# A change to a kernel

A Trainium2 kernel in raw Bass. Each change is traced through the code before it is run; then its result is given, and at the end why.

## The inputs

From the reference program:

~~~python
D_MODEL = 1024
BATCH = 1
SEQ = 256
DEPTH = 2
N_A_LAYERS = DEPTH // 2
N_B_LAYERS = DEPTH - N_A_LAYERS
D_FF = 2816
CHUNK = 128
GMLP_HALF = 2 * D_MODEL
GMLP_GROUPS = 16
GMLP_GROUP_DIM = GMLP_HALF // GMLP_GROUPS
N_HEADS = 8
QK_NOPE = 128
QK_ROPE = 64
V_DIM = 128
KV_RANK = 256
Q_RANK = 512
Q_BLOCK = 128
ROPE_THETA = 10000.0
RMS_EPS = 1e-6
LN_EPS = 1e-5
NEG_INF = -1e30
DEPTH_2 = 1
RET_HEADS = 4
RET_DK = 64
RET_DV = 128
RET_QK = RET_HEADS * RET_DK
RET_V = RET_HEADS * RET_DV
FOX_HEADS = 8
FOX_DH = 64
FOX_W = FOX_HEADS * FOX_DH
D_FF_2 = -(-8 * D_MODEL // (3 * 256)) * 256
ROPE_BASE = 10000.0
EPS = 1e-6
IN_SIZES = (RET_QK, RET_QK, RET_V, RET_V, FOX_W, FOX_W, FOX_W, FOX_HEADS, D_MODEL, D_MODEL)
IN_COLS = sum(IN_SIZES)
_drawn_inputs = setup_inputs
def setup_inputs(seed=0):
    out = dict(first_inputs(seed))
    for name, value in second_inputs(seed + 1).items():
        if name != "x":
            out[name + "_2"] = value
    return out
def setup_inputs(seed=0):
    import zlib
    import numpy as np
    out = dict(_drawn_inputs(seed))
    spreads = {}
    factors = {'ffn_post_g': 3.545,
     'mix_pre_g': 2.775,
     'gmlp_ln_g': 6.568,
     'gmlp_ln_b': 6.641,
     'gmlp_b_s': 4.179,
     'kv_norm_g': 4.416,
     'kv_a_norm_g': 4.601,
     'mla_q_norm_g': 8.0,
     'g_mix_2': 6.411,
     'g_ret_norm_2': 8.0,
     'g_fox_q_2': 8.0,
     'g_fox_k_2': 8.0,
     'g_ffn_2': 7.154}
    for name, (base, spread) in spreads.items():
        noise = np.random.default_rng([zlib.crc32(name.encode()), seed]).standard_normal(out[name].shape)
        drawn = base * np.exp(spread * noise) if base else spread * noise
        out[name] = __import__('jax').numpy.asarray(drawn.astype(out[name].dtype))
    for name, factor in factors.items():
        out[name] = (out[name] * factor).astype(out[name].dtype)
    return out
~~~

## The kernel

This version passes the check below. Parts that the changes do not touch are left out, as marked.

~~~python
from contextlib import ExitStack
import math
import numpy as np
import concourse.bass as bass
from concourse import mybir
ALU = mybir.AluOpType
ACT = mybir.ActivationFunctionType
AX_X = mybir.AxisListType.X
F32 = mybir.dt.float32
F32R = mybir.dt.float32r
I32 = mybir.dt.int32
P = 128
BANK = 512
SLOTS = 6
UNIT = 1024
# ... lines 16 to 36 left out
    half = rope // 2
# ... lines 38 to 47 left out
def build(nc, a, out):
    S, D = a["x"].shape[1:]
    TT = S // P
    KC = D // P
    F = a["ffn_w_gate"].shape[-1]
    FT = 256
    NF = F // FT
    HALF = a["gmlp_ln_g"].shape[-1]
    GROUPS = a["gmlp_w_s"].shape[1]
    GD = HALF // GROUPS
    R_KV = a["kv_a_norm_g"].shape[0]
    R_Q = a["mla_q_norm_g"].shape[1]
    ROPE = a["w_dkv"].shape[1] - R_KV
# ... lines 61 to 73 left out
    with ctx:
# ... lines 75 to 77 left out
        def sem(name):
            if name not in sems:
                sems[name] = ctx.enter_context(nc.semaphore(name))
            return sems[name]
# ... lines 82 to 84 left out
        kthi = sb("kthi", [P, 16, S], F32R)
        ktlo = sb("ktlo", [P, 16, S], F32R)
        hthi = sb("hthi", [P, 2, S], F32R)
        htlo = sb("htlo", [P, 2, S], F32R)
# ... lines 89 to 91 left out
        hid = sb("hid", [P, TT, FT])
        ident = sb("ident", [P, P])
        mask = sb("mask", [P, 3 * P])
        gcol = sb("gcol", [P, P])
        half_neg = sb("half_neg", [P, 40])
# ... lines 97 to 101 left out
        ps = ctx.enter_context(nc.psum_tensor("ps", [P, 8, BANK], F32))
        def view(at, *dims):
            n = math.prod(dims)
            v = arena[:, at:at + n]
            names = "abcd"[:len(dims)]
            if len(dims) == 1:
                return v
            return v.rearrange(f"p ({' '.join(names)}) -> p {' '.join(names)}", **dict(zip(names[1:], dims[1:])))
# ... lines 110 to 143 left out
        f_high_low = whi[:, 4, 0:16 * KC].rearrange("p (c n) -> p c n", n=16)
        cos2, sin2 = sb("cos2", [P, TT, RH]), sb("sin2", [P, TT, RH])
# ... lines 146 to 151 stand in the diff
        for names, ap in (
            (("ffn00", "ffn01", "ffn10", "ffn11"), a["ffn_pre_g"].rearrange("l f (c p) -> (l f c) p", p=P)),
            (("mix0", "mix1"), a["mix_pre_g"].rearrange("l (c p) -> (l c) p", p=P)),
# ... lines 155 to 170 left out
        def st(name, n=1):
            if name not in cols:
                cols[name] = (at[0], n)
                at[0] += n
                assert at[0] <= 400
            c, n = cols[name]
            return stat[:, c:c + n]
# ... lines 178 to 183 left out
        def pre(k, t):
            root(f"pre_{k}{t}", 1.0 / D, RMS_EPS)
        def post(k, t, by):
            root(f"post_{k}{t}", 1.0, RMS_EPS / by ** 2, signals=2, halves=2)
            square_scale[f"post_{k}{t}"] = 1.0 / math.sqrt(D) / by
        def after_ffn(k, following):
            post(k, 0, 0.5); post(k, 1, 0.5); pre(following, 0); pre(following, 1)
# ... lines 191 to 217 left out
        slot_used = [sem(f"slot_used{i}") for i in range(SLOTS)]
# ... lines 219 to 234 left out
        def _(sp):
            use = [0] * SLOTS
            def take(s):
                use[s] += 1
                return use[s] - 1
            def load(s, n, first, second):
                if not (isinstance(n, int) and n == 0):
                    sp.wait_ge(lo_done[s], n)
                for dst, src in (first, second):
                    sp.dma_start(dst, src).then_inc(raw_in[s], 16)
# ... lines 245 to 249 left out
            def rows(s, n, w, c):
                wc = w[:, bass.ds(c, 1), :].rearrange("p c n -> p (c n)")
                load(s, n, (raw[:, s, 0:512], wc[:, 0:512]), (raw[:, s, 512:1024], wc[:, 512:1024]))
            def chunked(w):
                return w.rearrange("(c p) n -> p c n", p=P)
            def ffn_first(w_gate, w_up):
# ... lines 256 to 261 stand in the diff
                    rows(4 + f, take(4 + f), down, f)
                for s in range(4):
                    gate_up(s, take(s), gate, up, FT)
                ahead, behind = [n - 1 for n in use[:4]], [n - 1 for n in use[4:]]
                parts = len(between) + 1
                for part in range(parts):
                    with sp.Fori(1 + part * (NF - 2) // parts, 1 + (part + 1) * (NF - 2) // parts) as j:
                        for s in range(4):
                            gate_up(s, j + ahead[s], gate, up, j * FT + FT)
                        for f in range(2):
                            rows(4 + f, j + behind[f], down, j * 2 + f)
                    if part < len(between):
# ... lines 274 to 283 stand in the diff
            def tile512(s, n, w, col):
                load(s, n, (pair(s)[:, 0, :], w[:, 2 * s, bass.ds(col, BANK)]),
                     (pair(s)[:, 1, :], w[:, 2 * s + 1, bass.ds(col, BANK)]))
            def wide(w, col0, tiles):
                base = list(use)
# ... lines 289 to 300 left out
            sp.dma_start(ident[:], a["c_ident"]).then_inc(sem("ident_in"), 16)
            r, n, ap = gain_rows[0]
            sp.dma_start(grow[r:r + n, :], ap).then_inc(sem("early_in"), 16)
            sp.dma_start(freq, a["c_freq"]).then_inc(sem("pos_in"), 16)
            with nc.allow_non_contiguous_dma(reason="256 positions"):
                sp.dma_start(pos_i[:], a["positions"][0].rearrange("(t p) -> p t", p=P)).then_inc(sem("pos_in"), 16)
            sp.dma_start(h[:, 0, :], tokens(0)).then_inc(sem("x_in0"), 16)
            ffn_first(a["ffn_w_gate"][0, 0], a["ffn_w_up"][0, 0])
            sp.dma_start(h[:, 1, :], tokens(1)).then_inc(sem("x_in1"), 16)
            posts = [0]
            def load_post(g):
                k = posts[0]
                if k >= 2:
                    sp.wait_ge(sem("h_new"), 4 * (k - 1))
                sp.dma_start(gpost[:, k % 2, :], g.partition_broadcast(P)).then_inc(sem(f"gpost_in{k % 2}"), 16)
                posts[0] += 1
            def load_ws(half):
                sp.wait_ge(sem("gcol_ready"), 2)
                sp.wait_ge(sem("rope_ready"), 1)
                g = slice(half * GROUPS // 2, (half + 1) * GROUPS // 2)
                sp.dma_start(ws_sb[:, g, :], a["gmlp_w_s"][0, g].rearrange("g t c -> t g c")).then_inc(sem("ws_in"), 16)
            def load_constants():
                sp.dma_start(mask[:], a["c_mask"]).then_inc(sem("mask_in"), 16)
                sp.dma_start(cos2[:], a["c_cos"].rearrange("(t p) d -> p t d", p=P)).then_inc(sem("rope2_in"), 16)
                sp.dma_start(sin2[:], a["c_sin"].rearrange("(t p) d -> p t d", p=P)).then_inc(sem("rope2_in"), 16)
                sp.dma_start(bfor[:], a["b_forget_2"][0].partition_broadcast(P)).then_inc(sem("bfor_in"), 16)
            def load_ln(dst, src, half):
                cut = slice(half * HALF // 2, (half + 1) * HALF // 2)
# ... lines 329 to 399 left out
            for t in range(TT):
                for half in range(2):
                    sp.wait_ge(sem("h_new"), 29 + 2 * t + half)
                    cut = slice(half * BANK, (half + 1) * BANK)
# ... lines 404 to 435 left out
        def _(act):
            use = [0] * SLOTS
            seen = {}
            own = [0]
            def count(name, by=1):
                seen[name] = seen.get(name, 0) + by
                return seen[name]
            def high(s, n, gain=None, width=None, each=None):
                act.wait_ge(raw_in[s], n * 32 + 32)
                if not (isinstance(n, int) and n == 0):
                    act.wait_ge(slot_used[s], n)
                if gain is not None:
                    for c in range(2):
                        cut, k = slice(c * BANK, c * BANK + (width or BANK)), gain_col[gain] + 2 * s + c
# ... lines 450 to 455 left out
            def take(s):
                use[s] += 1
                return use[s] - 1
            def highs(slots, gain=None, width=None):
                for s in slots:
                    high(s, take(s), gain, width)
            def following(gain=None, width=None):
                return lambda s: high(s, take(s), gain, width)
# ... lines 464 to 466 left out
            def tile0():
                act.wait_ge(sem("tile0_done"), count("tile0_done"))
            def ffn_first(name, pre):
                more = following(name)
                act.wait_ge(*rooted(pre + "0"))
                tile0()
                gated_tile(0, pre)
                for s in range(3):
                    more(s)
                act.wait_ge(*rooted(pre + "1"))
                act.wait_ge(slot_used[3], use[3])
                gated_tile(1, pre)
                more(3)
            def ffn_rest(name, pre, then=None):
                base, b = [n - 1 for n in use], seen.get("hid_full", 0)
                def turned_hidden(j):
                    act.wait_ge(sem("hid_full"), j + (b + 1))
# ... lines 484 to 491 stand in the diff
                        high(s, j + base[s], name)
                    act.wait_ge(slot_used[3], j + base[3])
                    for t in range(TT):
                        gated_tile(t, pre)
                    high(3, j + base[3], name)
                    for s in (4, 5):
                        high(s, j + base[s])
# ... lines 499 to 520 stand in the diff
                if sum_before[name]:
                    act.wait_ge(sem("sum_ready"), sum_before[name])
                nc.scalar.activation(sq_out[:, t, 0:src.shape[-1]] if part is None
                                     else sq_out[:, t, part * BANK:(part + 1) * BANK], src, ACT.Square,
                                     scale=square_scale.get(name, 1.0), accum_out=st("s_" + name)[:, part or 0:(part or 0) + 1]).then_inc(sem("sum_ready"), 1)
            def acc_squares(name, t, half):
                if half == 0:
                    act.wait_ge(sem("acc_half"), count("acc_half"))
                squares(ps[:, 2 * t + half, :], f"{name}{t}", t, half)
            def h_squares(name, t):
                count("h_new", 2)
                act.wait_ge(sem("h_new"), seen["h_new"])
                squares(h[:, t, :], f"{name}{t}", t, None)
            def flip_high(t, bank, at=0):
# ... lines 535 to 549 stand in the diff
                h_squares(pre, 1)
            def after_rows(post, pre, done, then):
                then(0)
                then(1)
                if not post:
                    count("tile0_done")
# ... lines 556 to 562 left out
                if post:
                    acc_squares(post, 1, 0)
                flip_high(0, 7, 4)
                if post:
# ... lines 567 to 572 stand in the diff
            def wide(pairs, gain, root, func, dst, then, opening, between=None):
                base = list(use)
                def tile(i, par, more, first=False):
# ... lines 576 to 586 left out
                    act.wait_ge(slot_used[3], i * 2 + (base[3] + par))
# ... lines 588 to 612 left out
            highs([0, 1, 2, 3], "ffn00")
            act.wait_ge(sem("x_in1"), 16)
# ... lines 615 to 628 stand in the diff
                    nc.scalar.copy(wst[:, 4 * r:4 * r + 4, :].rearrange("p g t -> p (g t)"), ps[:, r, :]
                                   ).then_inc(sem("wst_ready"), 1)
            wide(4, "mix0", "pre_mix0", ACT.Gelu_apprx_tanh, lambda t, c: vu[:, t, bass.ds(c, BANK)], following(), True,
                 spatial_weights)
            highs([4, 5])
            for r in range(GROUPS // 2):
                act.wait_ge(sem("flip_full"), count("flip_full"))
                nc.scalar.copy(kthi[:, 2 * r:2 * r + 2, :].rearrange("p c n -> p (c n)"), ps[:, 6 + r % 2, :]
                               ).then_inc(sem("flip_high"), 1)
                if r >= 2 and r < 7:
# ... lines 639 to 648 stand in the diff
            def ckv_out(t):
                act.wait_ge(*rooted(f"pre_kv{t}"))
                nc.scalar.activation(ckv[:, t, :], ps[:, 4 + t, 0:R_KV + ROPE], ACT.Copy,
# ... lines 652 to 664 left out
            nc.scalar.copy(kthi[:, 8:10, :].rearrange("p c n -> p (c n)"), ps[:, 6, :]).then_inc(sem("flip_high"), 1)
            act.wait_ge(sem("krt_full"), 1)
            nc.scalar.copy(krt, ps[:, 7, 0:S]).then_inc(sem("krt_ready"), 1)
            act.wait_ge(*gate_up_done)
            for t in range(TT):
                gated_tile(t, "pre_kv")
# ... lines 671 to 674 left out
            for half in range(2):
                for b in range(2):
                    act.wait_ge(sem("knt_full"), 2 * half + b + 1)
                    nc.scalar.copy(knt[:, 4 * half + 2 * b:4 * half + 2 * b + 2, :].rearrange("p c n -> p (c n)"),
                                   ps[:, 4 + b, :]).then_inc(sem("knt_ready"), 1)
                if half == 0:
# ... lines 681 to 688 stand in the diff
                act.wait_ge(*rooted(f"pre_mix1{t}"))
# ... lines 690 to 709 left out
            def queries_out(half):
                act.wait_ge(slot_used[UQ[4 * half + 3]], q_uses[half])
# ... lines 712 to 738 left out
            def outputs_high(i):
                act.wait_ge(sem("flip_full"), count("flip_full"))
                nc.scalar.copy(kthi[:, i:i + 2, :].rearrange("p c n -> p (c n)"), ps[:, 7, :]
                               ).then_inc(sem("flip_high"), 1)
            def between_heads(i):
# ... lines 744 to 750 left out
                if i == H - 1:
                    highs(WO[6:8])
            exponentials("mla", MLA_SCALE, p_sb, pt_sb, lambda i, t: st(f"mla_sum{i % 2}", TT)[:, t:t + 1], between_heads)
# ... lines 754 to 763 stand in the diff
                           ).then_inc(hi_done[4], 1)
            take(4)
            f_done = latest(4)
# ... lines 767 to 770 left out
            def mix2_half(n, t):
                if t:
                    act.wait_ge(*latest(3))
# ... lines 774 to 778 left out
            mix2_out(0, 0, ACT.Silu).then_inc(sem("mix_read"), 1)
# ... lines 780 to 782 left out
            act.wait_ge(*latest(3))
            mix2_out(0, 1, ACT.Silu).then_inc(sem("mix_read"), 1)
            more(3)
            for n in range(1, 4):
# ... lines 787 to 793 left out
                act.wait_ge(*latest(3))
# ... lines 795 to 844 left out
                               ).then_inc(sem("flip_high"), 1)
# ... lines 846 to 887 left out
            count("tile0_done")
            flip_high(0, 4)
            flip_high(0, 5, 4)
            flip_high(1, 6)
            flip_high(1, 7, 4)
# ... lines 893 to 900 stand in the diff
            use = [0] * SLOTS
            seen = {}
            own = [0]
            def count(name, by=1):
                seen[name] = seen.get(name, 0) + by
                return seen[name]
# ... lines 907 to 911 left out
            def f32(x):
                return x.bitcast(F32)
            def low(s, n, gain=None, width=None, each=None):
                dve.wait_ge(hi_done[s], n + 1)
                if gain is not None:
                    for c in range(2):
                        cut, k = slice(c * BANK, c * BANK + (width or BANK)), gain_col[gain] + 2 * s + c
# ... lines 919 to 928 left out
            def take(s):
                use[s] += 1
                return use[s] - 1
            def lows(slots, gain=None, width=None):
                for s in slots:
                    low(s, take(s), gain, width)
            def following(gain=None, width=None):
                return lambda s: low(s, take(s), gain, width)
            def gated_tile(t, pre, n):
                dve.wait_ge(sem("silu_done"), n)
                nc.vector.scalar_tensor_tensor(out=hid[:, t, :], in0=ps[:, 4 + t, FT:2 * FT], scalar=st(f"r_{pre}{t}"),
                                               in1=hid[:, t, :], op0=ALU.mult, op1=ALU.mult
                                               ).then_inc(sem("hid_ready"), 1)
            def ffn_first(name, pre):
                more = following(name)
                count("tile0_done")
                gated_tile(0, pre, count("silu_done"))
                for s in range(3):
                    more(s)
                gated_tile(1, pre, count("silu_done"))
                more(3)
            def ffn_rest(name, pre, then=None):
                base, b, b_ht = [n - 1 for n in use], seen["silu_done"] - 2, seen.get("ht_high", 0)
                def turned_hidden(j):
                    dve.wait_ge(sem("ht_high"), j + (b_ht + 1))
                    nc.vector.tensor_tensor(htlo[:].rearrange("p c n -> p (c n)"), ps[:, 6, :],
                                            f32(hthi[:]).rearrange("p c n -> p (c n)"), ALU.subtract
                                            ).then_inc(sem("ht_low"), 1)
# ... lines 957 to 964 stand in the diff
                        low(s, j + base[s], name)
                    for t in range(TT):
                        gated_tile(t, pre, j * 2 + (b + t + 1))
                    low(3, j + base[3], name)
                    for s in (4, 5):
                        low(s, j + base[s])
                    turned_hidden(j)
# ... lines 972 to 991 stand in the diff
                return slot_used[s], use[s]
            def acc_gained(post, k, t, half):
                dve.wait_ge(*sums(f"{post}{t}", half + 1))
                if t == 0 and half == 0:
                    dve.wait_ge(sem(f"gpost_in{k % 2}"), 16 * (k // 2 + 1))
                cut = slice(half * BANK, (half + 1) * BANK)
                mark(nc.vector.tensor_tensor(fg[:, t, cut], ps[:, 2 * t + half, :], gpost[:, k % 2, cut], ALU.mult))
            def renew(name, t):
                dve.wait_ge(*rooted(f"{name}{t}"))
                settle()
                for half in range(2):
                    cut = slice(half * BANK, (half + 1) * BANK)
                    nc.vector.scalar_tensor_tensor(out=h[:, t, cut], in0=fg[:, t, cut], scalar=st(f"r_{name}{t}"),
                                                   in1=h[:, t, cut], op0=ALU.mult, op1=ALU.add).then_inc(sem("h_new"), 1)
            def tile0():
                dve.wait_ge(sem("tile0_done"), count("tile0_done"))
            def flip_low(t, bank, at=0):
                dve.wait_ge(sem("flip_high"), count("flip_high"))
                cut = slice(t * P, (t + 1) * P)
                nc.vector.tensor_tensor(ktlo[:, at:at + 4, cut], ps[:, bank, :].rearrange("p (c n) -> p c n", c=4),
                                        f32(kthi[:, at:at + 4, cut]), ALU.subtract).then_inc(sem("kt_ready"), 1)
            def flip_low_pair(c, bank):
                dve.wait_ge(sem("flip_high"), count("flip_high"))
# ... lines 1015 to 1027 stand in the diff
                flip_low(1, 6)
                flip_low(1, 7, 4)
            def after_rows(post, k, done, then):
                def renewed(t):
                    if post:
                        renew(post, t)
                    else:
                        for half in range(2):
                            cut = slice(half * BANK, (half + 1) * BANK)
# ... lines 1037 to 1041 left out
                    count("tile0_done")
# ... lines 1043 to 1054 left out
                else:
                    dve.wait_ge(*done)
# ... lines 1057 to 1059 left out
            def wide(pairs, gain, then):
                base = list(use)
# ... lines 1062 to 1113 left out
            flip_low(0, 6)
            flip_low(0, 7, 4)
# ... lines 1116 to 1127 stand in the diff
            for k in range(2 * V_TILES):
                if k + 1 < 2 * V_TILES:
                    lows([0, 1, 2, 3], "mix0")
# ... lines 1131 to 1144 left out
                if V_TILES <= k < V_TILES + TT:
                    t = k - V_TILES
                    nc.vector.tensor_scalar(v_sb[:, t, :], v_sb[:, t, :], mv[:, t, 0:1], st("r_ln")[:, t:t + 1],
                                            ALU.subtract, ALU.mult).then_inc(sem("v_normed"), 1)
# ... lines 1149 to 1159 left out
            for r in range(GROUPS // 2):
# ... lines 1161 to 1163 left out
                if r == 0:
                    lows([4, 5])
                if r >= 2 and r < 7:
# ... lines 1167 to 1176 stand in the diff
            count("tile0_done")
            for s in range(3):
# ... lines 1179 to 1200 left out
                gated_tile(t, "pre_kv", count("silu_done"))
# ... lines 1202 to 1206 left out
            for half in range(2):
                dve.wait_ge(*v_done[half])
                nc.vector.tensor_copy(v_mla[:, :, half * 512:(half + 1) * 512], ps[:, 6:8, :]).then_inc(sem("v_read"), 1)
                if half == 0:
# ... lines 1211 to 1218 stand in the diff
            uq_low(1)
            count("tile0_done")
# ... lines 1221 to 1284 left out
                                                      op0=ALU.mult, op1=ALU.add)
            softmax("mla", MLA_SCALE, p_sb, mla_mask, between_heads)
# ... lines 1287 to 1296 stand in the diff
            nc.vector.tensor_tensor(f_raw, f_raw, gcol[:, k:k + KC].unsqueeze(2).to_broadcast([P, KC, 8]), ALU.mult
                                    ).then_inc(sem("f_gained"), 1)
# ... lines 1299 to 1301 left out
            count("tile0_done")
# ... lines 1303 to 1461 left out
            flip_low(1, 7, 4)
            lows(OUT2[4:6])
# ... lines 1464 to 1475 stand in the diff
        @block.tensor
        def _(pe):
            use = [0] * SLOTS
            seen = {}
            def count(name, by=1):
                seen[name] = seen.get(name, 0) + by
                return seen[name]
            def product(dst, lhs, rhs, first, last):
                nc.tensor.matmul(dst, lhs[0], rhs[0], start=first, stop=False)
                nc.tensor.matmul(dst, lhs[0], rhs[1], start=False, stop=False)
                return nc.tensor.matmul(dst, lhs[1], rhs[0], start=False, stop=last)
            def kt(c, t=None):
                cut = slice(0, S) if t is None else slice(t * P, t * P + P)
                return kthi[:, c, cut], ktlo[:, c, cut]
            def ht(c, t):
                return hthi[:, c, t * P:t * P + P], htlo[:, c, t * P:t * P + P]
            def slot(s, cut):
                return cut(whi[:, s, :]), cut(wlo[:, s, :])
            def made(s, n):
                pe.wait_ge(lo_done[s], n + 1)
            def take(s):
                use[s] += 1
                return use[s] - 1
# ... lines 1499 to 1508 left out
            def flip_h(k, t):
                def renewed(b):
                    if k:
                        pe.wait_ge(sem("h_new"), 4 * (k - 1) + 2 * t + b + 1)
                    elif b == 0:
                        pe.wait_ge(sem(f"x_in{t}"), 16)
                flip(t, lambda c, t: h[:, t, c * P:(c + 1) * P], ready=renewed)
# ... lines 1516 to 1524 left out
            def opening(k, n_of, width=BANK):
                base = seen["kt_ready"] - 2
                for t in range(TT):
# ... lines 1528 to 1539 left out
                    if t == 0:
                        ins.then_inc(sem("tile0_done"), 1)
# ... lines 1542 to 1548 left out
            def row_unit(slots, c, last):
# ... lines 1550 to 1553 left out
                ins.then_inc(slot_used[s], 1)
            def end_rows(slots, chunks, k):
                tail = range(chunks - 4, chunks)
                for t in range(TT):
                    for c in tail[:2]:
# ... lines 1559 to 1561 left out
                        if t:
                            ins.then_inc(slot_used[slots[c]], 1)
                    for half in range(2):
                        for c in tail[2:]:
# ... lines 1566 to 1570 left out
                            if t and half:
                                ins.then_inc(slot_used[slots[c]], 1)
                        if half == 0:
                            ins.then_inc(sem("acc_half"), 1)
                    if t == 0:
                        ins.then_inc(sem("tile0_done"), 1)
            def hid_turn(bank, t, at):
                for c in range(2):
                    ins = nc.tensor.transpose(ps[:, bank, at(c):at(c) + P], hid[:, t, c * P:(c + 1) * P], ident[:])
                return ins
            def ffn_first(k):
# ... lines 1582 to 1608 stand in the diff
                        made(s, j + base[s])
                        for c in range(2):
# ... lines 1611 to 1613 left out
                        if t:
                            ins.then_inc(slot_used[s], 1)
                    return ins
                pe.wait_ge(sem("hid_ready"), b + 1)
# ... lines 1618 to 1620 left out
                down(0, first=True)
                hid_flip(1)
                with pe.Fori(2, NF - 1) as j:
# ... lines 1624 to 1653 stand in the diff
                    pe.wait_ge(sem("wide_read"), i * 2 + (b + par + 1))
                    if first:
                        opening(k, lambda s: base[s])
# ... lines 1657 to 1672 left out
            flip_h(0, 0)
            pe.wait_ge(sem("gcol_ready"), 1)
            ffn_first(0)
# ... lines 1676 to 1683 stand in the diff
                    turn(r, lambda c: ws_sb[:, 4 * r + c, :]).then_inc(sem("wst_full"), 1)
# ... lines 1685 to 1693 left out
            def gmlp_out(r):
                pe.wait_ge(sem("kt_ready"), kt_base + r + 1)
                for c in (2 * r, 2 * r + 1):
# ... lines 1697 to 1700 left out
                    ins.then_inc(slot_used[s], 1)
# ... lines 1702 to 1717 left out
            pe.wait_ge(sem("kt_ready"), kt_base + GROUPS // 2)
# ... lines 1719 to 1726 stand in the diff
            pe.wait_ge(sem("ckv_ready"), TT)
# ... lines 1728 to 1741 left out
            pe.wait_ge(sem("hid_ready"), seen["hid_ready"] + TT)
            for half in range(2):
# ... lines 1744 to 1757 left out
                for t in range(TT):
                    for c, s in enumerate(units):
                        ins = product(ps[:, 6 + t, :], kt(8 + c, t),
                                      slot(s, lambda x: x.rearrange("p (h n) -> p h n", h=4)[:, :, P:2 * P]), c == 0, c == 1)
                        if t == TT - 1:
# ... lines 1763 to 1770 stand in the diff
            for t in range(TT):
                pe.wait_ge(sem("qlat_ready"), t + 1)
                flip(t, lambda c, t: qlat[:, t, c * P:(c + 1) * P], (6 + t,))
            pe.wait_ge(sem("kt_ready"), seen["kt_ready"])
# ... lines 1775 to 1784 left out
            def q_nope(half, b):
                units = UQ[4 * half:4 * half + 4]
                for e in range(2):
                    at_ = (2 * b + e) * QW
                    for c, s in enumerate(units):
                        ins = product(ps[:, NOPE_BANK[half][b], e * S:(e + 1) * S], slot(s, lambda x: x[:, at_:at_ + P]), kt(c),
                                      c == 0, c == 3)
                        if b and e:
                            ins.then_inc(slot_used[s], 1)
# ... lines 1794 to 1855 left out
            attention("mla", mla_scores, mla_output, p_sb, "mla_p_ready", pt_sb, mla_out)
# ... lines 1857 to 1864 stand in the diff
            def mix2_tile(n):
# ... lines 1866 to 1870 left out
            def mix2_half(n, t):
                pe.wait_ge(sem("mix_read"), 2 * (n - (2 if n < 7 else 1)) + t + 1)
                for s in range(4):
# ... lines 1874 to 1878 left out
                    if t:
                        ins.then_inc(slot_used[s], 1)
# ... lines 1881 to 1896 left out
            ins.then_inc(slot_used[4], 1)
# ... lines 1898 to 2036 left out
                    ins.then_inc(sem("tile0_done"), 1)
# ... lines 2038 to 2066 left out
~~~

## The check

Each version is built for the chip and then run in the instruction-level simulator with its race detector on. The run must end, and the outputs must be finite and agree with the reference within bounds. A version can fail by a data race, a semaphore race, a deadlock, NaN or inf, wrong values, a read of memory that it has not written, or a refusal by the build. The simulator fills memory that was never written with NaN and refuses most reads of bytes that still belong to an earlier tile.

## Change 1, to the kernel above

~~~diff
--- before.py
+++ after.py
@@ -146,6 +146,9 @@
         bfor = sb("bfor", [P, 8])
         logf, cum = view(o + 5888, 3, TT * 8), view(o + 5936, TT, 8)
         ncumt = view(o + 5632, S)[0:8]
+        def extra(k):
+            return view(1152 if k < 2 else 5248, 2, UNIT)
+        xhi, xlo = (x[:, 8:16, :].rearrange("p (f c) n -> p f (c n)", f=2) for x in (kthi, ktlo))
         gain_col = {}
         gain_rows = []
         row = 0
@@ -256,6 +259,7 @@
                 gate, up = chunked(w_gate), chunked(w_up)
                 for s in range(4):
                     gate_up(s, take(s), gate, up, 0)
+            ffns = [0]
             def ffn_rest(w_gate, w_up, w_down, between=(), following=None):
                 gate, up, down = chunked(w_gate), chunked(w_up), chunked(w_down)
                 for f in range(2):
@@ -274,10 +278,14 @@
                         between[part]()
                 for s in range(SLOTS):
                     use[s] += NF - 2
+                xraw = extra(ffns[0])
+                ffns[0] += 1
+                for f in range(2):
+                    for half in range(2):
+                        cut = slice(half * BANK, (half + 1) * BANK)
+                        sp.dma_start(xraw[:, f, cut], down[:, 2 * NF - 2 + f, cut]).then_inc(sem(f"end_in{f}"), 16)
                 if following:
                     following()
-                for f in range(2):
-                    rows(4 + f, take(4 + f), down, 2 * NF - 2 + f)
             def ffn(w_gate, w_up, w_down, between=(), following=None):
                 ffn_first(w_gate, w_up)
                 ffn_rest(w_gate, w_up, w_down, between, following)
@@ -484,8 +492,13 @@
                     nc.scalar.copy(hthi[:].rearrange("p c n -> p (c n)"), ps[:, 6, :]).then_inc(sem("ht_high"), 1)
                 def turned_tile(t):
                     act.wait_ge(sem("hid_full"), b + NF + t)
-                    nc.scalar.copy(hthi[:, :, t * P:(t + 1) * P], ps[:, 6 + t, 0:2 * P].rearrange("p (c n) -> p c n", c=2)
-                                   ).then_inc(sem("ht_high"), 1)
+                    cut = slice(t * P, (t + 1) * P)
+                    if t == 0:
+                        nc.scalar.copy(hthi[:, :, cut], ps[:, 6, 0:2 * P].rearrange("p (c n) -> p c n", c=2)
+                                       ).then_inc(sem("ht_high"), 1)
+                    for f in range(2 * t):
+                        act.wait_ge(*latest(4 + f))
+                        nc.scalar.copy(hthi[:, f, cut], ps[:, 7, f * P:(f + 1) * P]).then_inc(sem("ht_high"), 1)
                 turned_hidden(0)
                 with act.Fori(1, NF - 1) as j:
                     for s in range(3):
@@ -499,22 +512,26 @@
                     turned_hidden(j)
                 for s in range(SLOTS):
                     use[s] += NF - 2
+                n = count("ffns")
+                xraw = extra(n - 1)
+                for f in range(2):
+                    act.wait_ge(sem(f"end_in{f}"), 32 * n)
+                    nc.scalar.copy(xhi[:, f, :], xraw[:, f, :]).then_inc(sem("x_high"), 1)
                 tile0()
                 gated_tile(0, pre)
-                highs([4])
                 turned_tile(0)
-                highs([5])
                 last = slot_used[3], use[3]
                 if then:
                     for s in range(2):
                         then(s)
                 act.wait_ge(*last)
                 gated_tile(1, pre)
-                if then:
-                    for s in (2, 3):
-                        then(s)
-                turned_tile(1)
                 count("hid_full", NF + 1)
+                if not then:
+                    turned_tile(1)
+                    return None
+                then(2)
+                return lambda: turned_tile(1), lambda: then(3)
             def latest(s):
                 return slot_used[s], use[s]
             def squares(src, name, t, part):
@@ -535,15 +552,17 @@
                 act.wait_ge(sem("flip_full"), count("flip_full"))
                 nc.scalar.copy(kthi[:, at:at + 4, t * P:(t + 1) * P], ps[:, bank, :].rearrange("p (c n) -> p c n", c=4)
                                ).then_inc(sem("flip_high"), 1)
-            def after_ffn(post, pre, done):
+            def after_ffn(post, pre, rest):
                 acc_squares(post, 0, 0)
                 tile0()
                 acc_squares(post, 0, 1)
+                for later in rest:
+                    later()
                 acc_squares(post, 1, 0)
                 flip_high(0, 6)
-                act.wait_ge(*done)
+                flip_high(0, 7, 4)
+                act.wait_ge(sem("down_done"), count("down_done"))
                 acc_squares(post, 1, 1)
-                flip_high(0, 7, 4)
                 h_squares(pre, 0)
                 flip_high(1, 6)
                 flip_high(1, 7, 4)
@@ -567,6 +586,7 @@
                     act.wait_ge(*done)
                     acc_squares(post, 1, 1)
                 h_squares(pre, 0)
+                nc.scalar.activation(st("table"), half_neg[:, 0:1], ACT.Silu)
                 flip_high(1, 6)
                 flip_high(1, 7, 4)
                 h_squares(pre, 1)
@@ -615,14 +635,14 @@
             squares(h[:, 1, :], "pre_ffn001", 1, None)
             flip_high(1, 6)
             flip_high(1, 7, 4)
+            ffn_first("ffn00", "pre_ffn00")
             highs([4, 5])
-            ffn_first("ffn00", "pre_ffn00")
             act.wait_ge(sem("ang_ready"), 2)
             nc.scalar.activation(rcos[:], turns, ACT.Sin)
             nc.scalar.activation(rsin[:], red, ACT.Sin).then_inc(sem("rope_ready"), 1)
             act.wait_ge(sem("gcol_ready"), 2)
-            ffn_rest("ffn00", "pre_ffn00", following("mix0"))
-            after_ffn("post_ffn00", "pre_mix0", latest(5))
+            rest = ffn_rest("ffn00", "pre_ffn00", following("mix0"))
+            after_ffn("post_ffn00", "pre_mix0", rest)
             def spatial_weights():
                 for r in range(GROUPS // 4):
                     act.wait_ge(sem("wst_full"), r + 1)
@@ -639,10 +659,10 @@
                     highs(W_OUT[2 * r + 2:2 * r + 4])
             done = latest(W_OUT[-1])
             after_rows("post_mix0", "pre_ffn01", done, following("ffn01"))
+            ffn_first("ffn01", "pre_ffn01")
             highs([4, 5])
-            ffn_first("ffn01", "pre_ffn01")
-            ffn_rest("ffn01", "pre_ffn01", following("kv", R_KV + ROPE))
-            after_ffn("post_ffn01", "pre_kv", latest(5))
+            rest = ffn_rest("ffn01", "pre_ffn01", following("kv", R_KV + ROPE))
+            after_ffn("post_ffn01", "pre_kv", rest)
             more = following("ffn10")
             def ukv_high(i):
                 high(UKV[i], take(UKV[i]), width=UNIT, each=gain_col["kva"] + i % 2)
@@ -681,8 +701,8 @@
                     highs([4, 5])
             more(2)
             more(3)
-            ffn_rest("ffn10", "pre_kv", following("mix1"))
-            after_ffn("post_ffn10", "pre_mix1", latest(5))
+            rest = ffn_rest("ffn10", "pre_kv", following("mix1"))
+            after_ffn("post_ffn10", "pre_mix1", rest)
             def uq_high(i):
                 high(UQ[i], take(UQ[i]), width=768, each=gain_col["q"] + i % 4)
             def q_out(t):
@@ -754,10 +774,10 @@
             outputs_high(H - 2)
             done = latest(WO[-1])
             after_rows("post_mix1", "pre_ffn11", done, following("ffn11"))
+            ffn_first("ffn11", "pre_ffn11")
             highs([4, 5])
-            ffn_first("ffn11", "pre_ffn11")
-            ffn_rest("ffn11", "pre_ffn11", following("mix2"))
-            after_ffn("post_ffn11", "pre_mix2", latest(5))
+            rest = ffn_rest("ffn11", "pre_ffn11", following("mix2"))
+            after_ffn("post_ffn11", "pre_mix2", rest)
             act.wait_ge(sem("f_gained"), 1)
             act.wait_ge(*latest(4))
             nc.scalar.copy(f_high_low[:, :, 0:8], raw[:, 4, 0:8 * KC].rearrange("p (c n) -> p c n", c=KC)
@@ -893,8 +913,8 @@
             highs(OUT2[4:6])
             highs(OUT2[6:8])
             after_rows(None, "pre_ffn2", None, following("ffn2"))
+            ffn_first("ffn2", "pre_ffn2")
             highs([4, 5])
-            ffn_first("ffn2", "pre_ffn2")
             ffn_rest("ffn2", "pre_ffn2")
         @block.vector
         def _(dve):
@@ -957,8 +977,13 @@
                 def turned_tile(t):
                     dve.wait_ge(sem("ht_high"), b_ht + NF + t)
                     cut = slice(t * P, (t + 1) * P)
-                    nc.vector.tensor_tensor(htlo[:, :, cut], ps[:, 6 + t, 0:2 * P].rearrange("p (c n) -> p c n", c=2),
-                                            f32(hthi[:, :, cut]), ALU.subtract).then_inc(sem("ht_low"), 1)
+                    if t == 0:
+                        nc.vector.tensor_tensor(htlo[:, :, cut], ps[:, 6, 0:2 * P].rearrange("p (c n) -> p c n", c=2),
+                                                f32(hthi[:, :, cut]), ALU.subtract).then_inc(sem("ht_low"), 1)
+                    for f in range(2 * t):
+                        dve.wait_ge(sem("ht_high"), b_ht + NF + 1 + f)
+                        nc.vector.tensor_tensor(htlo[:, f, cut], ps[:, 7, f * P:(f + 1) * P], f32(hthi[:, f, cut]),
+                                                ALU.subtract).then_inc(sem("ht_low"), 1)
                 turned_hidden(0)
                 with dve.Fori(1, NF - 1) as j:
                     for s in range(3):
@@ -972,20 +997,25 @@
                 for s in range(SLOTS):
                     use[s] += NF - 2
                 count("silu_done", 2 * (NF - 2))
+                n = count("ffns")
+                xraw = extra(n - 1)
+                for f in range(2):
+                    dve.wait_ge(sem("x_high"), 2 * n - 1 + f)
+                    nc.vector.tensor_tensor(xlo[:, f, :], xraw[:, f, :], f32(xhi[:, f, :]), ALU.subtract
+                                            ).then_inc(sem("x_low"), 1)
                 count("tile0_done")
                 gated_tile(0, pre, count("silu_done"))
-                lows([4])
                 turned_tile(0)
-                lows([5])
                 if then:
                     for s in range(2):
                         then(s)
                 gated_tile(1, pre, count("silu_done"))
-                if then:
-                    for s in (2, 3):
-                        then(s)
-                turned_tile(1)
-                count("ht_high", NF + 1)
+                count("ht_high", NF + 2)
+                if not then:
+                    turned_tile(1)
+                    return None
+                then(2)
+                return lambda: turned_tile(1), lambda: then(3)
             def acc(t):
                 return ps[:, 2 * t:2 * t + 2, :].rearrange("p a b -> p (a b)")
             def latest(s):
@@ -1015,13 +1045,15 @@
                 nc.vector.tensor_tensor(ktlo[:, c:c + 2, :].rearrange("p c n -> p (c n)"), ps[:, bank, :],
                                         f32(kthi[:, c:c + 2, :]).rearrange("p c n -> p (c n)"), ALU.subtract
                                         ).then_inc(sem("kt_ready"), 1)
-            def after_ffn(post, k, done):
+            def after_ffn(post, k, rest):
                 count("tile0_done")
                 acc_gained(post, k, 0, 0)
+                rest[0]()
                 acc_gained(post, k, 0, 1)
                 renew(post, 0)
+                rest[1]()
+                acc_gained(post, k, 1, 0)
                 flip_low(0, 6)
-                acc_gained(post, k, 1, 0)
                 flip_low(0, 7, 4)
                 acc_gained(post, k, 1, 1)
                 renew(post, 1)
@@ -1116,12 +1148,12 @@
             lows([0, 1, 2, 3], "ffn00")
             flip_low(1, 6)
             flip_low(1, 7, 4)
+            ffn_first("ffn00", "pre_ffn00")
             lows([4, 5])
-            ffn_first("ffn00", "pre_ffn00")
             dve.wait_ge(sem("gcol_full"), 2)
             nc.vector.tensor_copy(gcol[:, early_rows:row], ps[:, 7, 0:row - early_rows]).then_inc(sem("gcol_ready"), 1)
-            ffn_rest("ffn00", "pre_ffn00", following("mix0"))
-            after_ffn("post_ffn00", 0, latest(5))
+            rest = ffn_rest("ffn00", "pre_ffn00", following("mix0"))
+            after_ffn("post_ffn00", 0, rest)
             count("tile0_done")
             mv = st("mv", 16).rearrange("p (k two) -> p k two", two=2)
             V_TILES = HALF // BANK
@@ -1167,10 +1199,10 @@
                     lows(W_OUT[2 * r + 2:2 * r + 4])
             done = latest(W_OUT[-1])
             after_rows("post_mix0", 1, done, following("ffn01"))
+            ffn_first("ffn01", "pre_ffn01")
             lows([4, 5])
-            ffn_first("ffn01", "pre_ffn01")
-            ffn_rest("ffn01", "pre_ffn01", following("kv", R_KV + ROPE))
-            after_ffn("post_ffn01", 2, latest(5))
+            rest = ffn_rest("ffn01", "pre_ffn01", following("kv", R_KV + ROPE))
+            after_ffn("post_ffn01", 2, rest)
             more = following("ffn10")
             def ukv_low(i):
                 low(UKV[i], take(UKV[i]), width=UNIT, each=gain_col["kva"] + i % 2)
@@ -1211,8 +1243,8 @@
                     lows([4, 5])
             more(2)
             more(3)
-            ffn_rest("ffn10", "pre_kv", following("mix1"))
-            after_ffn("post_ffn10", 3, latest(5))
+            rest = ffn_rest("ffn10", "pre_kv", following("mix1"))
+            after_ffn("post_ffn10", 3, rest)
             def uq_low(i):
                 low(UQ[i], take(UQ[i]), width=768, each=gain_col["q"] + i % 4)
             uq_low(0)
@@ -1287,10 +1319,10 @@
             flip_low_pair(H - 2, 7)
             done = latest(WO[-1])
             after_rows("post_mix1", 4, done, following("ffn11"))
+            ffn_first("ffn11", "pre_ffn11")
             lows([4, 5])
-            ffn_first("ffn11", "pre_ffn11")
-            ffn_rest("ffn11", "pre_ffn11", following("mix2"))
-            after_ffn("post_ffn11", 5, latest(5))
+            rest = ffn_rest("ffn11", "pre_ffn11", following("mix2"))
+            after_ffn("post_ffn11", 5, rest)
             dve.wait_ge(raw_in[4], 32 * use[4] + 32)
             f_raw = raw[:, 4, 0:8 * KC].rearrange("p (c n) -> p c n", c=KC)
             k = gain_col["mix2"]
@@ -1464,12 +1496,15 @@
             lows(OUT2[6:8])
             done = latest(OUT2[7])
             after_rows(None, None, done, following("ffn2"))
+            ffn_first("ffn2", "pre_ffn2")
             lows([4, 5])
-            ffn_first("ffn2", "pre_ffn2")
             ffn_rest("ffn2", "pre_ffn2")
-            for t, done in enumerate(((sem("tile0_done"), count("tile0_done")), latest(5))):
-                dve.wait_ge(*done)
+            for t, done in enumerate(((sem("tile0_done"), count("tile0_done")), (sem("down_done"), 5))):
                 for half in range(2):
+                    if half == 0:
+                        dve.wait_ge(sem("acc_half"), 2 * 7 + t + 1)
+                    else:
+                        dve.wait_ge(*done)
                     cut = slice(half * BANK, (half + 1) * BANK)
                     nc.vector.tensor_tensor(h[:, t, cut], ps[:, 2 * t + half, :], h[:, t, cut], ALU.add
                                             ).then_inc(sem("h_new"), 1)
@@ -1582,27 +1617,27 @@
                 opening(k, lambda s: use[s])
                 for s in range(4):
                     take(s)
-            def ffn_rest():
-                b, b_ht = seen.get("hid_ready", 0), seen.get("hid_full", 0)
+            def ffn_rest(following=None):
+                b, b_ht = seen.get("hid_ready", 0), seen.get("ht_low", 0)
                 base = [n - 1 for n in use[:4]] + use[4:]
                 def hid_flip(j):
                     pe.wait_ge(sem("hid_ready"), j * 2 + (b + 2))
                     for t in range(TT):
                         ins = hid_turn(6, t, lambda c: c * S + t * P)
                     ins.then_inc(sem("hid_full"), 1)
-                def down_half(f, t, half, last, first=False):
+                def down_half(f, t, half, first=False):
                     rhs = slot(4 + f, lambda x: x[:, half * BANK:(half + 1) * BANK])
-                    return product(ps[:, 2 * t + half, :], ht(f, t), rhs, first and f == 0, last and f == 1)
-                def down_chunk(f, t, last, first=False):
+                    return product(ps[:, 2 * t + half, :], ht(f, t), rhs, first and f == 0, False)
+                def down_chunk(f, t, first=False):
                     for half in range(2):
-                        ins = down_half(f, t, half, last, first)
+                        ins = down_half(f, t, half, first)
                     return ins
                 def down(j, first=False):
                     pe.wait_ge(sem("ht_low"), j + (b_ht + 1))
                     for f in range(2):
                         made(4 + f, j + base[4 + f])
                         for t in range(TT):
-                            ins = down_chunk(f, t, False, first)
+                            ins = down_chunk(f, t, first)
                         ins.then_inc(slot_used[4 + f], 1)
                 def gate_up(j, t):
                     for s in range(4):
@@ -1624,30 +1659,39 @@
                     tile_product(lambda s: j + base[s])
                     down(j - 1)
                     hid_flip(j)
-                last = NF - 1
+                last, n = NF - 1, count("ffns")
+                def last_half(t, half):
+                    cut = slice(half * BANK, (half + 1) * BANK)
+                    for f in range(2):
+                        if t and not half:
+                            pe.wait_ge(sem("ht_low"), b_ht + NF + 1 + f)
+                        ins = product(ps[:, 2 * t + half, :], ht(f, t), (xhi[:, f, cut], xlo[:, f, cut]), False, f == 1)
+                    return ins
                 gate_up(last, 0).then_inc(sem("tile0_done"), 1)
-                down(last - 1)
+                pe.wait_ge(sem("ht_low"), last + b_ht)
+                for f in range(2):
+                    made(4 + f, last - 1 + base[4 + f])
+                    down_chunk(f, 0)
                 pe.wait_ge(sem("hid_ready"), b + 2 * last + 1)
                 hid_turn(6, 0, lambda c: c * P).then_inc(sem("hid_full"), 1)
                 gate_up(last, 1)
                 pe.wait_ge(sem("ht_low"), b_ht + NF)
-                for f in range(2):
-                    made(4 + f, last + base[4 + f])
-                down_half(0, 0, 0, True)
-                down_half(1, 0, 0, True).then_inc(sem("acc_half"), 1)
+                pe.wait_ge(sem("x_low"), 2 * n)
+                last_half(0, 0).then_inc(sem("acc_half"), 1)
+                last_half(0, 1).then_inc(sem("tile0_done"), 1)
                 pe.wait_ge(sem("hid_ready"), b + 2 * NF)
                 hid_turn(7, 1, lambda c: c * P).then_inc(sem("hid_full"), 1)
-                down_half(0, 0, 1, True)
-                down_half(1, 0, 1, True).then_inc(sem("tile0_done"), 1)
-                pe.wait_ge(sem("ht_low"), b_ht + NF + 1)
-                down_half(0, 1, 0, True)
-                down_half(1, 1, 0, True).then_inc(sem("acc_half"), 1)
-                down_half(0, 1, 1, True).then_inc(slot_used[4], 1)
-                down_half(1, 1, 1, True).then_inc(slot_used[5], 1)
+                for f in range(2):
+                    down_chunk(f, 1).then_inc(slot_used[4 + f], 1)
+                last_half(1, 0).then_inc(sem("acc_half"), 1)
+                if following:
+                    flip_h(following, 0)
+                last_half(1, 1).then_inc(sem("down_done"), 1)
                 for s in range(SLOTS):
-                    use[s] += NF - 1 + (s >= 4)
+                    use[s] += NF - 1
                 count("hid_ready", 2 * NF)
                 count("hid_full", NF + 1)
+                count("ht_low", NF + 2)
             def wide(pairs, k=None, between=None):
                 base, b = list(use), seen.get("wide_read", 0)
                 def tile(i, par, first=False):
@@ -1676,8 +1720,7 @@
             pe.wait_ge(sem("late_in"), 16 * (len(gain_rows) - 1))
             late = row - early_rows
             nc.tensor.transpose(ps[:, 7, 0:late], grow_late[0:late, :], ident[0:late, 0:late]).then_inc(sem("gcol_full"), 1)
-            ffn_rest()
-            flip_h(1, 0)
+            ffn_rest(1)
             def spatial_weights():
                 pe.wait_ge(sem("ws_masked"), 1)
                 for r in range(GROUPS // 4):
@@ -1719,8 +1762,7 @@
             count("kt_ready", GROUPS // 2)
             end_rows(W_OUT, GROUPS, 2)
             ffn_first(2)
-            ffn_rest()
-            flip_h(3, 0)
+            ffn_rest(3)
             opening(3, lambda s: use[s], width=R_KV + ROPE)
             for s in range(4):
                 take(s)
@@ -1763,8 +1805,7 @@
                             ins.then_inc(slot_used[s], 1)
             pe.wait_ge(sem("knt_ready"), 4)
             pe.wait_ge(sem("v_read"), 2)
-            ffn_rest()
-            flip_h(4, 0)
+            ffn_rest(4)
             opening(4, lambda s: use[s])
             for s in range(4):
                 take(s)
@@ -1857,8 +1898,7 @@
             pe.wait_ge(sem("kt_ready"), count("kt_ready", H // 2))
             end_rows(WO, H, 5)
             ffn_first(5)
-            ffn_rest()
-            flip_h(6, 0)
+            ffn_rest(6)
             opening(6, lambda s: use[s])
             for s in range(4):
                 take(s)
~~~

### Trace

1. Hunks, in order.
- Views: `extra(k)` (2 x 1024 fp32 of `arena` at 1152 or 5248); `xhi`/`xlo` over `kthi`/`ktlo` chunks 8 to 15.
- SP: the last two `w_down` chunks leave slots 4 and 5 and go to `xraw`, on `end_in0`/`end_in1`.
- ACT `ffn_rest`: the `xhi` copy (`x_high`), split `turned_tile(1)` on bank 7, two deferred closures; `after_ffn` runs them; `down_done` replaces `latest(5)`; `after_rows` gains a Silu on `st("table")`.
- ACT/DVE callers: `highs([4, 5])`/`lows([4, 5])` move behind `ffn_first`.
- DVE: `xlo` (`x_low`), split tile 1, `ht_high` total NF + 2, new tail waits on `acc_half` and `down_done`.
- PE: `ht_low` base, the last down product split by token tile, `flip_h(following, 0)` before the last half; callers drop their own `flip_h`.

2. Slot counts for 4 and 5. NF = 2816/256 = 11. SP takes one load before its loop and `use[s] += NF - 2` adds 9: 10 per FFN, j = 0..9. ACT and DVE take one at `highs([4, 5])`/`lows([4, 5])` plus 9. PE increments `slot_used[4 + f]` in `down(0)`, in the loop and in `down_chunk(f, 1).then_inc(slot_used[4 + f], 1)`, j = 0..9, and adds `NF - 1`. All agree at 10. The looped rows reach chunk 2*9+1 = 19; `down[:, 2 * NF - 2 + f, cut]` supplies 20 and 21.

3. `end_in`. Each f gets two DMAs of 16 per FFN, and ACT waits `32 * n`, the full total. Could FFN n+1's DMA fill it early? Its issue sits behind SP `lo_done` waits of later row loads, whose DVE lows follow the `xlo` subtraction in program order. DVE in turn waited on `x_high`. The wait for each f is met only by its own two halves.

4. `ht_high` by hand, first FFN. `turned_hidden` gives 10, tile 0 gives 11, tile 1's two copies give 12 and 13. DVE waits NF = 11, then NF+1 = 12, then 12 and 13; its new total is 13. `ht_low` has the same sequence. PE waits 1 for `down(0)`, `last + b_ht` = 10 for j = 9, 11 for `last_half(0, 0)`, and 12 and 13 in `last_half(1, 0)`. The PE base had to change from `hid_full` (12 per FFN) to `ht_low` (13), and it did. `hid_full` remains NF + 1 on PE and ACT.

5. Overwriting the hidden operand. PE reads tile 0 of j = 9 in `down_chunk(f, 0)`, then issues the turn that raises `hid_full`; the Trainium skill's TensorE page states that matmuls start and complete in program order, so ACT's tile 0 write comes after those reads. Tile 1 of j = 9 is still read by `down_chunk(f, 1)`. ACT does `act.wait_ge(*latest(4 + f))` with use = 10 before writing `hthi[:, f, cut]`; that count is posted by the tile 1 product itself. DVE's `htlo[:, f, cut]` follows `ht_high`. Closed for each f.

6. `xhi` in `kthi` 8..15. Eight chunks of 256 are 2 x 1024, matching the rearrange. FFN input uses chunks 0..7. Earlier users include GMLP output turns (`2 * r:2 * r + 2`, r to 7) and KV (`kt(8 + c, t)`), whose PE reads precede `ffn_rest` on PE; ACT writes after `hid_full` values posted later by PE. Later writers wait on PE turns issued after `last_half(1, 1)`. DVE writes `xlo` after `x_high`. PE waits `x_low` 2n, both halves. Both operands stay F32R, and the low part subtracts `f32(xhi)`.

7. `arena` at 1152 or 5248. Whether these words are free depends on the left-out layout of `vu`, `ws_sb` and the MLA tensors. The offset change at k = 2 shows only that two regions are chosen; no overlap can be derived.

8. Deadlock at the tail. PE: `last_half(0, 0)`, `(0, 1)`, turn of tile 1 after `hid_ready`, `down_chunk(f, 1)`, `last_half(1, 0)`, `flip_h`, `last_half(1, 1)`. DVE issued `gated_tile(1)` before returning, so the turn proceeds. ACT: both halves of tile 0, `turned_tile(1)`, `then(3)`, `acc_squares(1, 0)`, flips, `down_done`. DVE: `acc_gained(0, 0)`, `turned_tile(1)`, `acc_gained(0, 1)`, `renew(post, 0)`. `flip_h` needs `h_new` of tile 0 only, which needs tile 0's sums and, in DVE's order, `turned_tile(1)`; PE posts the `slot_used` counts for that before `flip_h`. PE waits for neither `flip_high(0, 6)` nor `flip_high(0, 7, 4)` before `last_half(1, 1)` posts `down_done`, so ACT's wait for it does not hold PE. The order of `sum_ready` increments (post 0, post 0, post 1, post 1) is kept.

9. Banks. `flip_h` writes 6 and 7 after `last_half(1, 0)` has waited for `ht_low` 13, so the bank 7 readers are finished. Do ACT and DVE meet in bank 7? ACT's f = 0 copy raises `ht_high` to 12, releasing DVE's f = 0 read; ACT's f = 1 copy waits only on `slot_used[5]`, not on DVE. The Trainium skill's PSUM page says colliding reads of one bank × quadrant count too, and no semaphore orders this pair. On timing: `slot_used[5]` comes six 512-column matmuls after `slot_used[4]`, at least about 1.3 µs warm; a 128-column ACT copy (about 0.3 µs) plus a 128-column subtraction (about 0.3 µs) fit in between. ACT reaches the first wait about one 512-column square after `tile0_done`, while six more matmuls precede `slot_used[4]`; DVE is free after `acc_gained(0, 0)`. No bytes are written, so it is no data race; an actual overlap is unlikely, though not excluded by a wait.

10. Final tail. `down_done` has one increment per FFN, five in total, matching 5 and ACT's `count` 1..4. `acc_half` wants 15 and 16: four FFNs give 8, two `end_rows` give 4, and the third row stage must give 2; its lines are left out. SP's `29 + 2 * t + half` on `h_new` shows seven earlier residual stages, consistent with 14. Bank 2t is final when its `acc_half` is posted, while PE writes other banks; bank 3 waits for `down_done`.

11. Reordered `highs([4, 5])`. SP's rows and gate loads wait only on earlier `lo_done`; ACT and DVE both have the new order, so no cycle forms. The Silu table line reads `half_neg`, whose writer is left out, and lies after an `h_new` wait; `st("table")` adds one column to a pool whose total cannot be formed.

12. Weighing. Every count, overwrite and wait chain visible closes. The riskiest new access is ACT's f = 1 read of bank 7 beside DVE's f = 0 read: unordered, read against read, and separated by the gap up to `act.wait_ge(*latest(4 + f))`. Next are the unseen arena bytes. The riskiest write, `hthi[:, f, cut]`, is closed by that same wait. The forecast is a pass, with a bank conflict as the leading alternative.

Verdict before the run: it passes the check (chance of passing: 64 in 100).

### Result

The version failed with a data race.

~~~text
PsumBankConflict: PSUM bank conflict (core 0): Activation READ(ps) and the earlier DVE READ(ps) both use PSUM bank 7, partitions 0-31, and nothing orders them: the earlier instruction is DVE instruction #182 and engine Activation is only synchronized with DVE instructions through #178.
Prior Instruction I-3437 : DVE TensorTensor wait:S[ht_high]>=12 out=[dt.float32r@htlo_set+128:[[512, 128], [1, 128]]] in=[dt.float32@ps_set+3584:[[4096, 128], [1, 128]], dt.float32@hthi_set+128:[[512, 128], [1, 128]]] op=AluOpType.subtract  update:S[ht_low]++1
Current Instruction I-1912 : ACT TensorCopy wait:S[slot_used5]>=10 out=[dt.float32r@hthi_set+384:[[512, 128], [1, 128]]] in=[dt.float32@ps_set+3712:[[4096, 128], [1, 128]]]  update:S[ht_high]++1
~~~

## Trying a fix

Step 9 found this pair. DVE's f = 0 subtraction, `wait:S[ht_high]>=12`, is the earlier bank 7 read; ACT's f = 1 copy holds only `S[slot_used5]>=10`. ACT needs DVE's f = 0 `ht_low`: NF + 1 = 12, plus NF + 2 per earlier FFN.

~~~diff
--- before.py
+++ after.py
@@ -499,4 +499,6 @@
                     for f in range(2 * t):
                         act.wait_ge(*latest(4 + f))
+                        if f:
+                            act.wait_ge(sem("ht_low"), (n - 1) * (NF + 2) + NF + f)
                         nc.scalar.copy(hthi[:, f, cut], ps[:, 7, f * P:(f + 1) * P]).then_inc(sem("ht_high"), 1)
                 turned_hidden(0)
~~~

The awaited `ht_low` is posted by the earlier read itself, so both engines take turns in bank 7 in all five FFNs. No cycle forms: DVE's f = 0 step needs only ACT's f = 0 copy, and the thirteenth increment follows ACT's f = 1 copy. Remaining risks are faults hidden so far: the arena bytes under `extra`, the unseen third row stage behind the final `acc_half` counts, and the size of `stat`. They leave moderate doubt. Chance of passing: 75 in 100.

The patched version passed the check.

The run confirms that ACT's f = 1 copy now waits for DVE's f = 0 subtraction in every FFN, and that no other fault shows in this check; the patched version was not run on a chip. The added count takes it that no left-out line raises `ht_low`; the clean run fits this, but the printed lines alone do not show it. This cures the fault. It gives up the overlap of those two steps in bank 7. The order could also come from DVE, by letting its f = 0 subtraction wait for both ACT copies. The doubts about the arena, `acc_half` and `stat` did not show as faults.

## Why change 1 failed

The deciding rule is on the Trainium skill's PSUM page: two engines in one bank and quadrant at the same time conflict, even when both read and their columns are disjoint. In the earlier kernel one copy and one subtraction served the whole tile, and the subtraction waited for that copy.

On a chip, reads that coincide would do harm: the page measured `PSUM_COLLISION` and wrong read data for ScalarE read against VectorE read.

The trace in hindsight. Step 9 went wrong in its conclusion. It found the exact pair and stated that "no semaphore orders this pair", then excused it by a time estimate and by "No bytes are written, so it is no data race". The PSUM page cited in that step counts reads against reads, so the missing order was itself the failure.

The 1.3 µs gap is not enforced either. If DVE's subtraction starts late, `slot_used[5]` may already be posted and nothing separates the two reads. The printed code shows work that the estimate left out: `then(2)` runs on both engines before the closures.

Step 12 repeated the error by stating that every visible "wait chain" closes, by ranking an unordered pair below a pass and crediting "the gap up to `act.wait_ge(*latest(4 + f))`". That wait protects `hthi[:, f, cut]` against PE's reads and says nothing about DVE's f = 0 subtraction in bank 7.

To carry over. When a PSUM copy and its paired subtraction on another engine are split into chunks, check that the second copy and the first subtraction are ordered, either way round, or that they use different banks or quadrants. A gap in time between unordered accesses to one bank and quadrant does not count as order, even for two reads.
